# A change to a kernel

A Trainium2 kernel in Tile. Each change is traced through the code before it is run; then its result is given, and at the end why.

## The inputs

From the reference program:

~~~python
D_MODEL = 1024
BATCH = 1
SEQ = 256
DEPTH = 2
N_MIXERS = 2
N_REC_LAYERS = (DEPTH + 1) // 2
N_ATT_LAYERS = DEPTH // 2
EPS = 1e-6
D_RNN = D_MODEL
RG_BLOCKS = 4
RG_BW = D_RNN // RG_BLOCKS
CONV_W = 4
RG_C = 8.0
H_ATT = 16
D_QK = 64
D_V = 64
D_LAT = 128
H_IDX = 8
D_IDX = 64
TOPK_MAX = 256
Q_BLOCK = 128
ATT_SCALE = D_QK ** -0.5
IDX_W_SCALE = (H_IDX ** -0.5) * (D_IDX ** -0.5)
ATT_IN_SPLITS = [H_ATT * D_QK,
                 H_ATT * D_QK + D_LAT,
                 H_ATT * D_QK + D_LAT + H_IDX * D_IDX,
                 H_ATT * D_QK + D_LAT + H_IDX * D_IDX + D_IDX]
ATT_IN_DIM = ATT_IN_SPLITS[-1] + H_IDX
NUM_BUCKETS = 32
MAX_DISTANCE = 128
MAX_EXACT = NUM_BUCKETS // 2
D_FF = 4 * D_MODEL
DEPTH_2 = 1
GRID_W = 64
CTX_LEN = 256
D_BRANCH = D_MODEL // 2
NA_HEAD_DIM = 64
NA_HEADS = D_BRANCH // NA_HEAD_DIM
WIN_ROWS = 8
WIN_COLS = 16
Q_COLS = 16
BAND_COLS = min(Q_COLS + WIN_COLS, GRID_W)
SHORT_CONV_W = 3
CONF_CONV_W = 31
N_BRANCH = 3
NEG_INF = -1e30
def setup_inputs(seed=0):
    out = dict(first_inputs(seed))
    for name, value in second_inputs(seed + 1).items():
        if name != "x":
            out[name + "_2"] = value
    return out
def setup_inputs(seed=0):
    import zlib
    import numpy as np
    out = dict(_drawn_inputs(seed))
    spreads = {}
    factors = {'rec_b_a': 8.0,
     'rec_b_x': 8.0,
     'att_kv_norm_g': 7.488,
     'ctx_2': 2.742,
     'q_norm_g_2': 8.0,
     'k_norm_g_2': 8.0,
     'rpb_2': 52.912,
     'conv_conf_b_2': 8.0,
     'ln_conf_g_2': 5.851,
     'ln_conf_b_2': 25.811}
    for name, (base, spread) in spreads.items():
        noise = np.random.default_rng([zlib.crc32(name.encode()), seed]).standard_normal(out[name].shape)
        drawn = base * np.exp(spread * noise) if base else spread * noise
        out[name] = __import__('jax').numpy.asarray(drawn.astype(out[name].dtype))
    for name, factor in factors.items():
        out[name] = (out[name] * factor).astype(out[name].dtype)
    return out
~~~

## The kernel

This version passes the check below. Parts that the changes do not touch are left out, as marked.

~~~python
import math
from contextlib import ExitStack
import numpy as np
import concourse.bass as bass
import concourse.tile as tile
from concourse import mybir
from concourse._compat import with_exitstack
F32 = mybir.dt.float32
F32R = mybir.dt.float32r
BF = mybir.dt.bfloat16
AF = mybir.ActivationFunctionType
ALU = mybir.AluOpType
AX = mybir.AxisListType
PSUM = bass.MemoryType.PSUM
DRAM = bass.MemoryType.DRAM
BOFF = 3000
P = 128
S = 256
# ... lines 19 to 30 left out
LOWEST = -3e38
# ... lines 32 to 55 left out
def _constants():
    ident = np.eye(P, dtype=np.float32)
# ... lines 58 to 69 left out
    return ident, noncausal, onehot, win[:, ::-1]
# ... lines 71 to 76 left out
def _layout(i):
    i = {k: np.asarray(v) for k, v in i.items()}
    a = {}
    st = np.stack
    ident, noncausal, onehot, win = _constants()
    a["ident"], a["noncausal"], a["onehot"], a["win"] = ident, noncausal, onehot, win
# ... lines 83 to 95 left out
    a["vecs"] = np.concatenate([v[n] for n, _ in VEC_SPEC], axis=1)
# ... lines 97 to 117 left out
    hb = 512
    a["w_qkvz"] = st([_rows(w[:, c * hb:(c + 1) * hb], r * 256, 2) for c in (1, 2, 0, 3) for r in range(4)])
    a["w_cc"] = st([_cols_of(w, c * hb + P * j) for j in range(4) for c in (8, 9)]
                   + [_cols_of(w, 10 * hb + P * j) for j in range(4)])
    a["w_bb"] = st([_cols_of(w, c * hb + P * j) for j in range(4) for c in (5, 6, 4, 7)])
    a["w_gate"] = st([_cols_of(w, 11 * hb + b * D + 256 * jp + P * j)
# ... lines 124 to 135 left out
    return {k: np.ascontiguousarray(x) for k, x in a.items()}
class _Ctx:
    pass
def _tile_stack(ctx, tc, ins, out):
    nc = tc.nc
    K = _Ctx()
# ... lines 142 to 146 left out
    const = ctx.enter_context(tc.tile_pool(name="const", bufs=1))
# ... lines 148 to 156 left out
    def ps(name, tag="ps"):
        return psum.tile([P, 512], F32, name=name, tag=tag)
    xt = [act.tile([P, D], F32, name=f"x{t}") for t in range(2)]
    ident = const.tile([P, P], F32, name="ident")
    vecs = const.tile([P, NV], F32, name="vecs")
    nc.sync.dma_start(xt[0], ins["x"][0])
    nc.scalar.dma_start(ident, ins["ident"])
    nc.sync.dma_start(xt[1], ins["x"][1])
    nc.scalar.dma_start(vecs, ins["vecs"])
    def turned(o, src):
        return nc.tensor.transpose(o, src, ident)
    zero = const.tile([P, S], BF, name="zero")
    nc.vector.memset(zero, 0.0)
    warm_ps = psum.tile([P, 512], F32, name="warm_ps", tag="acc")
    def warm(n):
        for _ in range(n):
# ... lines 173 to 177 left out
    neg_half = const.tile([P, 1], F32, name="neg_half")
# ... lines 179 to 187 left out
    def wt_part(raw, hi, lo, src, sl):
        nc.sync.dma_start(raw[:, sl], src[:, sl])
        a = nc.scalar.activation(hi[:, sl], raw[:, sl], AF.Copy)
        wt.last = (nc.gpsimd if K.pool else nc.vector).tensor_sub(lo[:, sl], raw[:, sl], hi[:, sl].bitcast(F32))
# ... lines 192 to 203 left out
    def prod_a(o, c, xT, nk=KT, k0=0, col=0):
        for k in range(nk):
            mm3(o, [h[:, k0 + k, col * P:(col + 1) * P] for h in c], xT[k], k == 0, k == nk - 1)
# ... lines 207 to 212 left out
    def prod_rows(acc, src, k0, xk, first, last, order, late=False):
        c = [wt(src[k0 + k], 1) for k in range(2)]
        if late:
            for xi in range(2):
                for h, t in order:
                    for k in range(2):
                        for n, w in enumerate(c[k][:2 - xi]):
# ... lines 220 to 248 left out
    def rms_stat(src, scratch_name, power=neg_half, n=D):
        sq = sm.tile([P, D], F32, name="sq", tag="sq", bufs=1)
        s = sm.tile([P, 1], F32, name="ssq")
        nc.scalar.activation(sq[:, :n], src, AF.Square, accum_out=s)
        m = sm.tile([P, 1], F32, name="ms")
        nc.vector.tensor_scalar(m, s, 1.0 / n, EPS, op0=ALU.mult, op1=ALU.add)
# ... lines 255 to 257 left out
    def transposed(src, gname, order, w_next, mid, end):
# ... lines 259 to 262 left out
        def turn(t, half):
            b = banks[t, half] = ps("xT_ps")
            for i in range(4):
                k = 4 * half + i
                m = turned(b[:, i * P:(i + 1) * P], src[t][:, k * P:(k + 1) * P])
                if i == 0:
                    pin(m)
# ... lines 270 to 273 left out
        def highs(t, half):
            for k, sl, hi, lo in parts(t, half):
                pin(nc.scalar.activation(hi, sl, AF.Copy, scale=vec(gname, k)))
        def lows(t, half):
            for k, sl, hi, lo in parts(t, half):
                pin(nc.vector.scalar_tensor_tensor(lo, sl, vec(gname, k), hi.bitcast(F32),
# ... lines 280 to 284 left out
        turn(ta, 0)
        turn(ta, 1)
# ... lines 287 to 293 left out
        turn(tb, 0)
# ... lines 295 to 299 left out
        turn(tb, 1)
# ... lines 301 to 304 left out
    def transposed_first(x, gname, w, pool):
# ... lines 306 to 308 left out
        def mean_square(t):
            sq = sm.tile([P, D], F32, name="sq", tag="sq", bufs=1)
            s = sm.tile([P, 1], F32, name="ssq")
            pin(nc.scalar.activation(sq, x[t], AF.Square, accum_out=s))
            m = sm.tile([P, 1], F32, name="ms")
            pin(nc.vector.tensor_scalar(m, s, 1.0 / D, EPS, op0=ALU.mult, op1=ALU.add))
# ... lines 315 to 317 left out
        def normed(t, r):
            n = pool.tile([P, D], F32, name=f"xn{t}")
            K.normed = pin(nc.vector.tensor_scalar(n, x[t], r, None, op0=ALU.mult)).ins
            src.append(n)
# ... lines 322 to 326 left out
        for pr in range(KT // 2):
            b = ps("xT_ps")
# ... lines 329 to 332 left out
            banks.append(b)
        warm(WARM2)
        for pr, b in enumerate(banks):
            xh = act.tile([P, 2, S], F32R, name=f"xTh{2 * pr}")
            xl = act.tile([P, 2, S], F32R, name=f"xTl{2 * pr}")
            for j in range(2):
                pin(nc.scalar.activation(xh[:, j], b[:, j * S:(j + 1) * S], AF.Copy, scale=vec(gname, 2 * pr + j)))
# ... lines 340 to 344 left out
    def row_bcast(cols, name):
        b = ps("rb_ps")
        for t in range(2):
            m = nc.tensor.matmul(b[:, t * P:(t + 1) * P], cols[t].to_broadcast([P, P]), ident, start=True, stop=True)
# ... lines 349 to 355 left out
    def add_to_x(t, h):
        acc, scale = K.sums
        with tc.high_priority(offset=BOFF):
            sl = xt[t][:, h * 512:(h + 1) * 512]
            if scale is None:
                m = nc.vector.tensor_add(sl, sl, acc[t][h])
            else:
                m = nc.vector.scalar_tensor_tensor(sl, acc[t][h], scale[t], sl, op0=ALU.mult, op1=ALU.add)
            pin(m)
    def accs():
        return [[ps("acc_ps", "acc") for h in range(2)] for t in range(2)]
    def rec_layer():
        with tc.tile_pool(name="rec", bufs=2) as rp, tc.tile_pool(name="rec1", bufs=1) as r1:
            xT, first = transposed_first(xt, "mix0", ins["w_rec_in"][0], r1)
            def gate_constants():
# ... lines 371 to 382 left out
                eng.tensor_scalar(d, y, 2.0, None, op0=ALU.add)
# ... lines 384 to 391 left out
                eng.tensor_scalar(q, s2, 1.0 / 17, 1.0 / 15, op0=ALU.mult, op1=ALU.add)
                for m in (13, 11, 9, 7, 5, 3, 1):
                    eng.tensor_tensor(q, q, s2, op=ALU.mult)
                    eng.tensor_scalar(q, q, 1.0 / m, None, op0=ALU.add)
# ... lines 396 to 399 left out
                eng.tensor_tensor(sp4, q, ng, op=ALU.add)
                sp4n = r1.tile([P, 8], F32, name="sp4n")
                eng.tensor_scalar(sp4n, sp4, -1.0, None, op0=ALU.mult)
                hb = r1.tile([P, 16], F32, name="half_b")
                with tc.issue_after(rms_stat.last.ins):
                    eng.tensor_scalar(hb, vec("ba", 0, 16), 0.5, None, op0=ALU.mult)
                return sp4, sp4n, hb
            st = {}
            def phase1(n):
                b = ps("xr_ps", "ps" if n else "acc")
# ... lines 410 to 424 left out
                for j in range(2):
                    ct = 2 * n + j
                    nc.scalar.activation(xc[:, j], xr[:, j], AF.Identity, scale=vec("cw", 24 + ct),
                                         bias=vec("cb", ct))
                for j in range(2):
                    ct = 2 * n + j
                    for k in range(1, 4):
                        nc.vector.scalar_tensor_tensor(xc[:, j, k:], xr[:, j, :S - k], vec("cw", 8 * (3 - k) + ct),
                                                       xc[:, j, k:], op0=ALU.mult, op1=ALU.add)
                split(xc, hi, lo)
                st[n] = dict(xc=xc, hi=hi, lo=lo)
            def gate_rows(n):
                b = st[n]["g"] = ps("g_ps")
# ... lines 438 to 443 left out
            def phase2(n):
# ... lines 445 to 448 left out
                for m in range(2):
                    b = ps("ri_ps")
                    for j in range(2):
                        prod_a(b[:, j * S:(j + 1) * S], c, xk, nk=2, k0=m * 2, col=j)
                    pb.append(b)
# ... lines 454 to 457 left out
                for j in range(2):
                    ct = 2 * n + j
                    nc.scalar.activation(thr[:, j], pb[0][:, j * S:(j + 1) * S], AF.Tanh, scale=0.5,
                                         bias=hb[:, ct:ct + 1])
                    nc.scalar.activation(thi[:, j], pb[1][:, j * S:(j + 1) * S], AF.Tanh, scale=0.5,
                                         bias=hb[:, 8 + ct:9 + ct])
                    nc.scalar.activation(a[:, j], thr[:, j], AF.Exp, scale=sp4n[:, ct:ct + 1],
                                         bias=sp4n[:, ct:ct + 1])
                    nc.scalar.activation(tt[:, j], thr[:, j], AF.Tanh, scale=sp4[:, ct:ct + 1],
                                         bias=sp4[:, ct:ct + 1])
# ... lines 468 to 472 left out
                st["last"] = nc.vector.scalar_tensor_tensor(v[:, n], asq, 1.0, tt, op0=ALU.add, op1=ALU.mult)
                gx = r1.tile([P, 2, S], F32, name=f"gx{n}")
                nc.vector.scalar_tensor_tensor(gx, thi, 1.0, z["xc"], op0=ALU.add, op1=ALU.mult)
                z.update(a=a, gx=gx, beta=v[:, n])
            def roots():
                for n in range(4):
                    st["root"] = nc.scalar.activation(st["v"][:, n], st["v"][:, n], AF.Sqrt, scale=0.25)
                    behind(st["root"], st["last"])
            yT = {}
            def phase3(n):
# ... lines 483 to 487 left out
                for j in range(2):
                    nc.vector.tensor_tensor_scan(out=hs[:, j], data0=z["a"][:, j], data1=u[:, j], initial=0.0,
                                                 op0=ALU.mult, op1=ALU.add)
# ... lines 491 to 498 left out
            sp4, sp4n, hb = gate_constants()
# ... lines 500 to 507 left out
            for n in range(4):
                with tc.high_priority(offset=0):
# ... lines 510 to 516 left out
    def mlp(l, mt, hook):
# ... lines 518 to 530 left out
        def up_early(xT):
            first.append(ps("up_ps"))
            up_half(xT, [len(first) - 1], range(4))
        xT = transposed(xt, f"mlp{l}", order, lambda: ws.append(wt(w_up[1], KT)), up_early, up_early)
# ... lines 535 to 538 left out
        for t in range(2):
# ... lines 540 to 542 left out
            sc.append(r2)
        acc = accs()
        def up(g):
# ... lines 546 to 551 left out
            if 0 < g < 15:
                b = ps("up_ps")
# ... lines 554 to 558 left out
            for j in range(2):
                b = first[j] if g == 0 else ps("up_ps")
# ... lines 561 to 572 left out
        for g in range(16):
            cur = up(g)
            hook(g)
            if prev is not None and g < 15:
                down(g - 1, prev)
            if g < 15:
                prev = cur
        tail_rows(acc, ins[f"w_down{l}"], [(2 * g, [[m[:, k * S:(k + 1) * S] for m in hT] for k in range(2)])
                                          for g, hT in ((14, prev), (15, cur))])
        K.sums = acc, sc
    def att_layer():
        with tc.tile_pool(name="att", bufs=1) as a1, tc.tile_pool(name="att2", bufs=2) as a2:
            att_body(a1, a2)
    def att_body(a1, a2):
        K.pin = True
        c = [wt(ins["w_att_in"][0], 4)]
        cki = []
        def cki_rows(xT):
            if not cki:
                cki.append(ps("cki_ps"))
            t = len(cki) - 1
            o = cki[0][:, t * S:(t + 1) * S]
            for i in range(2):
                for k in range(KT):
                    xk = xT[k][i][:, t * P:(t + 1) * P]
                    for n, h in enumerate(c[k // 4][:2 - i]):
                        nc.tensor.matmul(o, xk, h[:, k % 4, :], start=i + k + n == 0, stop=i == 1 and k == KT - 1)
            cki.append(t)
        xT = transposed(xt, "mix1", (0, 1), lambda: c.append(wt(ins["w_att_in"][1], 4)), cki_rows, cki_rows)
        wq = [wt(ins["w_att_in"][2 + i], KT) for i in range(2)]
        K.pin = False
        rs = [rms_stat(xt[t], "r") for t in range(2)]
        b = cki[0]
        tz = a1.tile([P, 16, S], F32, name="tz")
        def load_tz(qs, after):
            for q in qs:
# ... lines 609 to 617 stand in the diff
        nc.vector.tensor_scalar(low[:, P:], noncausal, LOWEST, None, op0=ALU.mult)
        wis = []
        rB = row_bcast(rs, "rB")
        rB2 = rB[:, None, :].to_broadcast([P, 2, S])
        cks = []
        for t in range(2):
            v = a1.tile([P, 200], F32, name=f"cki{t}")
            nc.vector.tensor_scalar(v, b[:, t * S:t * S + 200], rs[t], None, op0=ALU.mult)
            rc = rms_stat(v[:, :P], "rc", n=P)
            kk = a2.tile([P, 2, 64], F32, name="ki2")
            nc.vector.tensor_copy(kk, v[:, None, P:P + 64].to_broadcast([P, 2, 64]))
            w = a1.tile([P, 8], F32, name=f"wi{t}")
            nc.vector.tensor_scalar(w, v[:, 192:200], IDX_W_SCALE, None, op0=ALU.mult)
            wis.append(w)
            cn = a2.tile([P, P], F32, name="cn")
            nc.vector.tensor_scalar(cn, v[:, :P], rc, None, op0=ALU.mult)
            cks.append((kk.rearrange("p a b -> p (a b)"), cn))
        K.pin = True
        wq += [wt(ins["w_att_in"][4 + i], KT) for i in range(2)]
        qiT = []
        def qi_pair(j, between=lambda: None):
            b = ps("qi_ps")
            for i in range(2):
                prod_a(b[:, i * S:(i + 1) * S], wq[2 * j + i], xT)
                if i == 0:
                    between()
            q = a1.tile([P, 2, S], F32, name=f"qiT{j}")
# ... lines 645 to 647 left out
        cT_ps = ps("cT_ps")
# ... lines 649 to 655 left out
        kiT = a1.tile([P, S], F32, name="kiT")
        cTh = a1.tile([P, S], F32R, name="cTh")
        cTl = a1.tile([P, S], F32R, name="cTl")
        qw = []
        def next_q():
            K.pool = len(qw) in (2, 3)
            qw.append(wt(ins["w_att_in"][6 + len(qw)], KT))
            K.pool = False
        def turned_c():
            turn_c()
            pin(nc.scalar.activation(kiT, cT_ps[:, S:], AF.Copy))
            pin(nc.scalar.activation(cTh, cT_ps[:, :S], AF.Copy, scale=vec("kvg")))
# ... lines 668 to 673 left out
        kT = []
        def k_part(j):
            b = ps("k_ps")
# ... lines 677 to 679 left out
            k = a1.tile([P, 2, S], F32, name=f"kT{j}")
            nc.scalar.activation(k.rearrange("p a b -> p (a b)"), b, AF.Copy)
            kT.extend([k[:, 0], k[:, 1]])
        vt = [a1.tile([P, D], F32, name=f"v{t}") for t in range(2)]
        def v_part(h):
            for t in range(2):
                b = ps("v_ps")
# ... lines 687 to 691 left out
        msk = []
        def scores(t):
            nk = P * (t + 1)
            sc = [a1.tile([P, nk], F32, name=f"score{t}_{i}") for i in range(2)]
            prev = low[:, S - nk:]
            hb = 512 // nk
            parts = []
            for g in range(8 // hb):
                b = ps("sc_ps")
                par, base = g % 2, (g // 2) * 2 * hb
                hl = [base + par + 2 * j for j in range(hb)]
                o = par * 64
                for j, h in enumerate(hl):
                    nc.tensor.matmul(b[:, j * nk:(j + 1) * nk], qiT[h // 2][o:o + 64, t * P:(t + 1) * P],
                                     kiT[o:o + 64, :nk], start=True, stop=True)
                r = a2.tile([P, 512], F32, name="sc_r")
                rl = nc.scalar.activation(r, b, AF.Relu)
                if t == 0:
                    load_tz((2 * g, 2 * g + 1), rl)
                for j, h in enumerate(hl):
                    pin(nc.vector.scalar_tensor_tensor(sc[0], r[:, j * nk:(j + 1) * nk], wis[t][:, h:h + 1], prev,
                                                       op0=ALU.mult, op1=ALU.add))
                    prev = sc[0]
                yield
            for rd in range(8):
                mx = a2.tile([P, 8], F32, name="top8")
                pin(nc.vector.max(out=mx, in_=sc[rd % 2]))
# ... lines 719 to 725 stand in the diff
            pin(nc.vector.scalar_tensor_tensor(dg, sc[0][:, nk - P:], TAKEN_CUT, noncausal,
                                               op0=ALU.is_gt, op1=ALU.max))
            pin(nc.vector.tensor_scalar(m[:, nk - P:], dg, NEG, None, op0=ALU.mult))
            msk.append(m)
        qT = []
        def q_half(i):
            if i == len(qw):
                next_q()
            if i % 2 == 0:
                q_half.b = ps("q_ps", "acc")
            b = q_half.b
            j = i % 2
            prod_a(b[:, j * S:(j + 1) * S], qw[i], xT)
            if j:
                q = a1.tile([P, 2, S], F32, name=f"qT{i // 2}")
                m = nc.vector.scalar_tensor_tensor(q, b.rearrange("p (j s) -> p j s", j=2), 0.125, rB2,
                                                   op0=ALU.mult, op1=ALU.mult)
                if K.pin:
                    pin(m)
                qT.extend([q[:, 0], q[:, 1]])
        oTh = [a1.tile([P, 4, S], F32R, name=f"oT_hi{hf}") for hf in range(2)]
        oTl = [a1.tile([P, 4, S], F32R, name=f"oT_lo{hf}") for hf in range(2)]
        class Group:
# ... lines 749 to 781 stand in the diff
            pp = ps("pT_ps")
            for j in range(len(hl)):
                for kt in range(t + 1):
                    turned(pp[:, j * nk + kt * P:j * nk + (kt + 1) * P],
                           sl[:, j, kt * P:(kt + 1) * P])
            pT = a2.tile([P, len(hl), nk], F32, name="pT", tag="pT", bufs=3)
            with tc.high_priority(offset=QOFF):
                if it % 2:
                    nc.scalar.activation(pT.rearrange("p a b -> p (a b)"), pp, AF.Copy)
                else:
                    nc.vector.tensor_copy(pT.rearrange("p a b -> p (a b)"), pp)
            return pT
        def weigh(gr, it, sl, hl, pT):
            hf, t = gr.hf, gr.t
            if gr.o is None:
                gr.o = ps("o_ps")
            for j, h in enumerate(hl):
                c = hf * 512 + h * 64
                for kt in range(t + 1):
                    m = nc.tensor.matmul(gr.o[:, h * 64:(h + 1) * 64], pT[:, j, kt * P:(kt + 1) * P],
                                         vt[kt][:, c:c + 64], start=kt == 0, stop=kt == t)
                    if j == 0 and kt == 0:
                        tc.keep_in_program_order(m)
            gr.left -= 1
            if gr.left == 0:
                rd = a2.tile([P, 8], F32, name="rden")
                nc.vector.reciprocal(rd, gr.den)
                ob = a2.tile([P, 8, 64], F32, name="o_sb")
                nc.vector.tensor_mul(ob, gr.o.rearrange("p (h d) -> p h d", h=8),
                                     rd[:, :, None].to_broadcast([P, 8, 64]))
                gr.ob = ob
                done.append(gr)
        done = []
        def finish():
            while done:
                gr = done.pop(0)
                hf, t = gr.hf, gr.t
                oT_ps = ps("oT_ps")
                for j in range(4):
                    m = turned(oT_ps[:, j * P:(j + 1) * P],
                               gr.ob[:, 2 * j:2 * j + 2].rearrange("p h d -> p (h d)"))
                    if j == 0:
                        tc.keep_in_program_order(m)
                split(oT_ps.rearrange("p (j s) -> p j s", j=4), oTh[hf][:, :, t * P:(t + 1) * P],
                      oTl[hf][:, :, t * P:(t + 1) * P])
        accl = []
        oc = {}
        def out_step(g, h, t):
            if not accl:
                accl.append(accs())
            if g not in oc:
                oc[g] = [wt(ins["w_att_o"][2 * g + k], 1) for k in range(2)]
            for k in range(2):
                kk = 2 * (g % 2) + k
                prod_b(accl[0][t][h], oc[g][k], 0, h, [m[g // 2][:, kk] for m in (oTh, oTl)], t,
                       g == 0 and k == 0, g == 3 and k == 1)
        def units(*fs):
            return [lambda f=f, a=a: f(*a) for f, *a in fs]
        def run(steps, n=1):
            for _ in range(n):
                next(steps, None)
        s0, s1 = scores(0), scores(1)
        run(s0, 2)
        next_q()
        for _ in range(4):
            run(s1)
            run(s0)
        q_half(0)
        next_q()
        run(s0)
        run(s1)
        K.pool = True
        uv = wt(ins["w_att_ukv"][1], 1)
        K.pool = False
        run(s0)
        run(s1)
        q_half(1)
        for _ in range(2):
            run(s0)
            run(s1)
        run(s0)
        q_half(2)
        q_half(3)
        v_part(0)
        next_q()
        run(s1, 5)
        K.pin = False
# ... lines 869 to 895 stand in the diff
        K.sums = accl[0], None
    def t5_bias_rows(const):
        rb = const.tile([NBKT, 16], F32, name="rel_bias")
        nc.gpsimd.dma_start(rb, ins["rel_bias"])
        oh = const.tile([NBKT, TZW], F32, name="onehot")
        nc.gpsimd.dma_start(oh, ins["onehot"])
        b = ps("t5_ps")
        nc.tensor.matmul(b[:16, :TZW], rb, oh, start=True, stop=True)
        r = const.tile([16, TZW], F32, name="t5_sb")
        nc.vector.tensor_copy(r, b[:16, :TZW])
        rows = dram.tile([16, TZW], F32, name="t5_rows")
        nc.gpsimd.dma_start(rows, r)
        return rows
    ada = {}
    def ada_start():
        cond = vec("cond", 0, 16)
        th = sm.tile([P, 16], F32, name="silu_t", bufs=1)
        behind(nc.scalar.activation(th, cond, AF.Tanh, scale=0.5), wt.last)
        nc.vector.scalar_tensor_tensor(th, th, 1.0, cond, op0=ALU.add, op1=ALU.mult)
        nc.vector.tensor_scalar(th, th, 0.5, None, op0=ALU.mult)
        ada.update(sc=th, ad=const.tile([P, 16, 2], F32, name="ada"))
    def ada_steps(pool):
        rows = []
        yield
        for n in range(2):
            c = pool.tile([P, D], F32, name=f"ada_c{n}", bufs=1)
            behind(nc.gpsimd.dma_start(c, ins["crow"][n].to_broadcast([P, D])), K.last)
            th = pool.tile([P, D], F32, name="ada_t", bufs=1)
            behind(nc.scalar.activation(th, c, AF.Tanh, scale=0.5), K.last)
            nc.vector.scalar_tensor_tensor(c, th, 1.0, c, op0=ALU.add, op1=ALU.mult)
            rows.append(c)
        yield
        dot = pool.tile([P, 16, 2], F32, name="ada_dot", bufs=1)
        for j in range(16):
            raw = raw_tile(ins["w_adaT"][j])
            for n in range(2):
                with tc.high_priority(offset=-DOT):
                    nc.vector.tensor_tensor_reduce(out=th, in0=raw, in1=rows[n], op0=ALU.mult, op1=ALU.add,
                                                   scale=1.0, scalar=0.0, accum_out=dot[:, j, n:n + 1])
            if j < 15:
                yield
        nc.vector.scalar_tensor_tensor(ada["ad"], dot, 0.5, vec("bada", 0, 16)[:, :, None].to_broadcast([P, 16, 2]),
                                       op0=ALU.mult, op1=ALU.add)
        yield
    def gate_steps(b1):
# ... lines 941 to 944 left out
        for k in range(KT):
            yield
            nc.vector.scalar_tensor_tensor(acc, raw_tile(ins["w_adag"][k]), ada["sc"][:, 2 * k:2 * k + 1], acc,
                                           op0=ALU.mult, op1=ALU.add)
    def ada_vectors():
        ad = ada["ad"]
        mod = []
        for n in range(2):
            g = const.tile([P, 8], F32, name=f"mod_g{n}")
            nc.vector.scalar_tensor_tensor(g, ad[:, 8:16, n], 1.0, vec("ng", 0, 8), op0=ALU.add, op1=ALU.mult)
            sh = const.tile([P, 8], F32, name=f"mod_s{n}")
            nc.vector.tensor_copy(sh, ad[:, 0:8, n])
            mod.append((g, sh))
        return mod
    def modulated(src, mod, tiles, scratch):
        out_t = []
        for _ in modulated_steps(src, mod, tiles, scratch, out_t):
            pass
        return out_t
    def modulated_steps(src, mod, tiles, scratch, out_t):
        g, sh = mod
        for pr in range(KT // 2):
            b = ps("mT_ps")
# ... lines 968 to 973 left out
            for j in range(2):
                k = 2 * pr + j
                nc.scalar.activation(f[:, j], b[:, j * S:(j + 1) * S], AF.Identity, scale=g[:, k:k + 1],
                                     bias=sh[:, k:k + 1])
# ... lines 978 to 981 left out
    def block2_early(b1, b2, early):
        mod = ada_vectors()
        fgB = b1.tile([P, D], F32, name="fg_row", tag="yT_hi2")
        behind(nc.sync.dma_start(fgB, ins["fgrow"].to_broadcast([P, D])), K.last)
# ... lines 986 to 990 left out
        for rl in range(2):
            behind(nc.sync.dma_start(nb[rl * 64:(rl + 1) * 64, :8 * NBH],
                                     bass.AP(tensor=rp.tensor, offset=rp.offset + 241 + rl * 64,
                                             ap=[[1, 64], [960, 8], [1, NBH]])), K.last)
        nc.vector.memset(nb[:, 8 * NBH:], 0.0)
        for q in range(4):
            sl = nb[:, q * 768:(q + 1) * 768].rearrange("p (a b) -> p a b", b=64)
            nc.vector.tensor_tensor(sl, sl, win[:, None, :].to_broadcast([P, 12, 64]), op=ALU.add)
        def nb_ap(t, h):
            o = h * NBH + 2 * t * 64
            a = nb[:, o:o + S]
            return bass.AP(tensor=a.tensor, offset=a.offset + S - 1,
# ... lines 1003 to 1005 left out
        for t in range(2):
# ... lines 1007 to 1010 left out
            cx.append(c)
        def shared(i, dt, name):
            return b1.tile([P, 2, S], dt, name=name, tag=f"sh{i}")
        hcT = []
        early.append((hcT, nb_ap, win, fgB, shared, mod))
# ... lines 1016 to 1018 left out
    def block2(b1, b2, early):
# ... lines 1020 to 1024 left out
        def banks(tag):
            return [ps("pj_ps", tag) for t in range(2)]
# ... lines 1027 to 1031 left out
        def square(src, s):
            sq = sm.tile([P, D], F32, name="sq", tag="sq", bufs=1)
            pin(nc.scalar.activation(sq, src, AF.Square, accum_out=s))
        def norm_steps(t):
# ... lines 1036 to 1045 left out
            pin(nc.vector.tensor_scalar(m, s[0], 1.0 / D, EPS, op0=ALU.mult, op1=ALU.add))
# ... lines 1047 to 1051 left out
            pin(nc.vector.tensor_scalar(m, m, 1.0 / D, EPS, op0=ALU.mult, op1=ALU.add))
# ... lines 1053 to 1058 left out
            K.cx.append((xm, xs, r0))
            yield
        def turn_mod(t):
            g, sh = mod[0]
            xm = K.cx[t][0]
            for half in range(2):
                b = ps("mT_ps")
# ... lines 1066 to 1071 left out
                for i in range(4):
                    k = 4 * half + i
                    pin(nc.scalar.activation(f[:, i], b[:, i * P:(i + 1) * P], AF.Identity, scale=g[:, k:k + 1],
                                             bias=sh[:, k:k + 1]))
# ... lines 1076 to 1081 left out
        kctx = banks("ps")
        K.pin = True
        n0, n1 = norm_steps(0), norm_steps(1)
        def ctx_rows(r):
            kw.append(wt(ins["w_qkvz"][r], 2))
# ... lines 1087 to 1103 left out
        cw.append(wt(ins["w_cc"][1], KT))
        K.pin = False
        for t, (xm, xs, r0) in enumerate(K.cx):
            nc.vector.tensor_scalar(xt[t], xs, r0, None, op0=ALU.mult)
        def half_tanh_mul(src, name):
            th = b2.tile(list(src.shape), F32, name=name, tag="s1", bufs=6)
            nc.scalar.activation(th, src, AF.Tanh, scale=0.5)
            nc.vector.scalar_tensor_tensor(th, th, 1.0, src, op0=ALU.add, op1=ALU.mult)
            return th
        def pair(src, i, ws=None):
            b = ps("z_ps", "acc")
            if ws is None:
# ... lines 1116 to 1124 left out
        hw = const.tile([P, 124], F32, name="half_ccw")
        with tc.issue_after(K.normed):
            nc.vector.tensor_scalar(hw, vec("ccw", 0, 124), 0.5, None, op0=ALU.mult)
        ones = const.tile([P, P], F32, name="ones")
        nc.vector.memset(ones, 1.0 / 512)
        half = const.tile([P, P], F32, name="half")
        nc.vector.memset(half, 0.5)
        qgs = const.tile([P, 1], F32, name="qgs")
        with tc.issue_after(K.normed):
            nc.vector.tensor_scalar(qgs, vec("qg"), 0.125, None, op0=ALU.mult)
        def head_stat(b):
# ... lines 1136 to 1139 left out
            nc.vector.tensor_scalar(s, s, 1.0 / 64, EPS, op0=ALU.mult, op1=ALU.add)
            r = b2.tile([P, 8], F32, name="hn_r")
            nc.gpsimd.tensor_tensor(r, s, neg_half.to_broadcast([P, 8]), op=ALU.pow)
            return b, r
        def head_scale(br, dst, t, gcol):
            b, r = br
            n = b2.tile([P, 8, 64], F32, name="hn_n", tag="s2", bufs=8)
            with tc.issue_after(wt.last.ins):
                nc.vector.tensor_mul(n, b.rearrange("p (h d) -> p h d", h=8), r[:, :, None].to_broadcast([P, 8, 64]))
# ... lines 1149 to 1151 left out
        for j in range(4):
# ... lines 1153 to 1157 left out
            nc.scalar.activation(th, b[:, S:], AF.Tanh, scale=0.5)
            nc.vector.scalar_tensor_tensor(u[:, 15:15 + S], th, 1.0, b[:, :S], op0=ALU.add, op1=ALU.mult)
            cu.append(u)
# ... lines 1161 to 1166 left out
        def conv_steps():
            for j in range(4):
                u = cu[j]
                a = b1.tile([P, S], F32, name=f"cc_a{j}")
                yield nc.vector.tensor_scalar(a, u[:, :S], hw[:, j:j + 1], vec("ccb", j), op0=ALU.mult, op1=ALU.add)
                for k in range(1, 31):
                    t = nc.vector.scalar_tensor_tensor(a, u[:, k:k + S], hw[:, 4 * k + j:4 * k + j + 1], a,
                                                       op0=ALU.mult, op1=ALU.add)
                    if k == 30:
                        cc.append(a)
                    yield t
        conv = conv_steps()
        def taps_on(n, after):
            for i in range(n):
                t = next(conv, None)
                if t is not None:
                    behind(t, after)
        def head_T(n, dst, t, gcol):
            tp = ps("hn_ps")
            for j in range(4):
                turned(tp[:, j * P:(j + 1) * P], n[:, 2 * j:2 * j + 2].rearrange("p h d -> p (h d)"))
            nc.scalar.activation(dst[:, :, t * P:(t + 1) * P], tp.rearrange("p (j s) -> p j s", j=4), AF.Copy,
                                 scale=gcol)
        kT = b1.tile([P, 4, S], F32, name="na_kT")
        qT = b1.tile([P, 4, S], F32, name="na_qT")
# ... lines 1192 to 1195 left out
        ns += [head_scale(stats[t], kT, t, vec("kg")) for t in range(2)]
        bk = [banks("acc"), banks("ps")]
# ... lines 1198 to 1204 left out
        for s in (0, 1):
            for t in range(2):
                v = b1.tile([P, 512], F32, name=f"na_v{s}{t}")
                nc.scalar.activation(v, bk[s][t], AF.Copy)
                vv.append(v)
# ... lines 1210 to 1214 left out
        ns = [head_scale(stats[t], qT, t, qgs) for t in range(2)]
        csz = []
        for i in range(2):
# ... lines 1218 to 1220 left out
            nc.scalar.activation(thf, b, AF.Tanh, scale=0.5)
            nc.vector.scalar_tensor_tensor(thf, thf, 1.0, b, op0=ALU.add, op1=ALU.mult)
# ... lines 1223 to 1226 left out
        def na_soft(t, h):
            if h == 0:
                dens.append(b2.tile([P, 8], F32, name="na_den"))
            o, pr = 64 * (h % 2), h // 2
            b = ps("na_l")
            q = qT[o:o + 64, pr, t * P:(t + 1) * P]
            nc.tensor.matmul(b[:, :S], q, kT[o:o + 64, pr], start=True, stop=True)
            nc.tensor.matmul(b[:, S:], q, kcT[o:o + 64, pr], start=True, stop=True)
            mx = b2.tile([P, 1], F32, name="na_mx")
            s = b2.tile([P, 512], F32, name="na_s", tag="s2", bufs=8)
            nc.vector.tensor_tensor_reduce(out=s.rearrange("p (a b) -> p a b", a=2),
                                           in0=b.rearrange("p (a b) -> p a b", a=2), in1=nb_ap(t, h),
                                           op0=ALU.add, op1=ALU.max, scale=1.0, scalar=LOWEST, accum_out=mx)
            nm = b2.tile([P, 1], F32, name="na_nm")
            nc.vector.tensor_scalar(nm, mx, -1.0, None, op0=ALU.mult)
            na_soft.last = nc.scalar.activation(s, s, AF.Exp, bias=nm, accum_out=dens[t][:, h:h + 1])
            return s
        def na_turn(s, h):
            pp = ps("na_pT")
            for kt in range(4):
                turned(pp[:, kt * P:(kt + 1) * P], s[:, kt * P:(kt + 1) * P])
            pT = b2.tile([P, 4, P], F32, name="na_p", tag="s2", bufs=8)
            pf = pT.rearrange("p a b -> p (a b)")
# ... lines 1250 to 1253 left out
            return pT
        def na_weigh(t, h, pT):
            if h == 0:
                ops.append(ps("na_o"))
            o_ps = ops[t]
            for kt in range(4):
                m = nc.tensor.matmul(o_ps[:, h * 64:(h + 1) * 64], pT[:, kt], vv[kt][:, h * 64:(h + 1) * 64],
# ... lines 1261 to 1263 left out
            if h == 7:
# ... lines 1265 to 1267 left out
                nc.vector.tensor_mul(ob, o_ps.rearrange("p (h d) -> p h d", h=8),
                                     rd[:, :, None].to_broadcast([P, 8, 64]))
                obs.append(ob)
        by = {}
        def bb_first(j):
# ... lines 1273 to 1281 left out
            for k in range(1, 3):
                nc.vector.scalar_tensor_tensor(y, u[:, k:k + S], vec("csw", 4 * k + j), y, op0=ALU.mult, op1=ALU.add)
# ... lines 1284 to 1292 left out
        def na_z():
# ... lines 1294 to 1296 left out
            for t in range(2):
                th = b2.tile([P, 512], F32, name="na_z", tag="s2", bufs=8)
                nc.scalar.activation(th, bk[0][t], AF.Tanh, scale=0.5)
                nc.vector.scalar_tensor_tensor(th, th, 1.0, bk[0][t], op0=ALU.add, op1=ALU.mult)
                zz.append(th)
        gts = []
        def gate_pair(i):
# ... lines 1304 to 1307 left out
            nc.scalar.activation(th.rearrange("p a b -> p (a b)"), b, AF.Tanh, scale=0.5)
            gts.append(th)
# ... lines 1310 to 1313 left out
        items = [(t, h) for t in range(2) for h in range(8)]
        pend = None
        for t, h in items:
            s = na_soft(t, h)
            if pend is not None:
                pT = na_turn(pend[2], pend[1])
                if fill:
                    fill.pop(0)()
                na_weigh(*pend[:2], pT)
                taps_on(5, na_soft.last)
            pend = (t, h, s)
        na_weigh(*pend[:2], na_turn(pend[2], pend[1]))
        for f in fill:
            f()
        for _ in conv:
            pass
        for t in range(2):
            obf = obs[t].rearrange("p h d -> p (h d)")
            nc.vector.scalar_tensor_tensor(obf, obf, 0.5, zz[t], op0=ALU.mult, op1=ALU.mult)
            tp = ps("na_oT")
# ... lines 1334 to 1338 left out
        for h in range(2):
            b = ps("gate_ps")
            nc.tensor.matmul(b, half, ada["gate"][:, h * 512:(h + 1) * 512], start=True, stop=True)
            nc.scalar.activation(gate[:, h * 512:(h + 1) * 512], b, AF.Copy)
        b = ps("mu_ps")
        for j in range(4):
            nc.tensor.matmul(b[:, :S], ones, cc[j], start=j == 0, stop=j == 3)
        bv = ps("var_ps")
# ... lines 1347 to 1355 left out
        nc.vector.tensor_scalar(va, va, EPS, None, op0=ALU.add)
        rs = sm.tile([P, 2], F32, name="ln_r")
        nc.gpsimd.tensor_tensor(rs, va, neg_half.to_broadcast([P, 2]), op=ALU.pow)
        rB = row_bcast([rs[:, 0:1], rs[:, 1:2]], "rB")
        hl = const.tile([P, 8], F32, name="half_ln")
        with tc.issue_after(K.normed):
            nc.vector.tensor_scalar(hl, vec("lng", 0, 8), 0.5, None, op0=ALU.mult)
        for j in range(4):
            nc.vector.tensor_mul(cc[j], cc[j], rB)
            th = b2.tile([P, S], F32, name="cc_th", tag="s1", bufs=6)
            nc.scalar.activation(th, cc[j], AF.Tanh, scale=hl[:, j:j + 1], bias=hl[:, 4 + j:5 + j])
            nc.vector.tensor_scalar(cc[j], cc[j], vec("lng", j), vec("lnb", j), op0=ALU.mult, op1=ALU.add)
            nc.vector.scalar_tensor_tensor(th, th, 1.0, cc[j], op0=ALU.add, op1=ALU.mult)
# ... lines 1369 to 1373 left out
        for hf in range(2):
            ms = [b1.tile([P, 2, S], F32, name=f"m{jp}", tag=("na_v10", "na_v11", "na_v00", "na_v01")[2 * hf + jp]) for jp in range(2)]
            for br in range(3):
                for jp in range(2):
                    c = wt(ins["w_bout"][2 * (3 * hf + br) + jp], 4)
                    b = ps("mg_ps")
                    for j in range(2):
                        for k in range(4):
                            col = j * P
                            mm3(b[:, j * S:(j + 1) * S], [h[:, k, col:col + P] for h in c],
                                [h[:, k] for h in yTs[br]], k == 0, k == 3)
                    g = gts[3 * (2 * hf + jp) + br]
                    bv = b.rearrange("p (a b) -> p a b", a=2)
                    dst = ms[jp] if br == 0 else g
                    nc.vector.scalar_tensor_tensor(dst, g, 1.0, bv, op0=ALU.add, op1=ALU.mult)
                    if br:
                        nc.vector.tensor_add(ms[jp], ms[jp], g)
            for jp in range(2):
                hi, lo = xtile(2 * hf + jp)
                split(ms[jp], hi, lo)
                prod_rows(acc, ins["w_o"], 2 * (2 * hf + jp), [[m[:, k] for m in (hi, lo)] for k in range(2)],
                          hf == 0 and jp == 0, hf == 1 and jp == 1, HT)
        for h in range(2):
            for t in range(2):
                sl = slice(h * 512, (h + 1) * 512)
                f = b2.tile([P, 512], F32, name="fin", tag="s2", bufs=8)
# ... lines 1400 to 1407 stand in the diff
        def hook0(g):
            if g == 0:
                K.steps = ada_steps(mp)
            if g == 2:
                K.t5_rows = t5_bias_rows(mp)
                K.noncausal = const.tile([P, P], F32, name="noncausal")
                behind(nc.gpsimd.dma_start(K.noncausal, ins["noncausal"]), K.last)
            next(K.steps, None)
            if g in (5, 8, 11):
                next(K.steps, None)
        mlp(0, lambda name, dt: mp.tile([P, 2 * S], dt, name=name), hook0)
    att_layer()
    with tc.tile_pool(name="blk", bufs=1) as b1, tc.tile_pool(name="blk2", bufs=2) as b2:
        early = []
        def hook1(g):
            if g == 3:
                K.gen = block2_early(b1, b2, early)
                K.gsteps = gate_steps(b1)
            if g >= 3:
                next(K.gen, None)
            if g >= 6:
                next(K.gsteps, None)
        mlp(1, lambda name, dt: b2.tile([P, 2 * S], dt, name=name, tag="s2", bufs=8), hook1)
        block2(b1, b2, early[0])
@with_exitstack
def kernel_body(ctx: ExitStack, tc: tile.TileContext, ins, out):
    _tile_stack(ctx, tc, ins, out)
def kernel(**inputs):
# ... lines 1436 to 1439 left out
    for name, a in _layout(inputs).items():
# ... lines 1441 to 1448 left out
~~~

## The check

Each version is built for the chip and then run in the instruction-level simulator with its race detector on. The run must end, and the outputs must be finite and agree with the reference within bounds. A version can fail by a data race, a semaphore race, a deadlock, NaN or inf, wrong values, a read of memory that it has not written, or a refusal by the build. The simulator fills memory that was never written with NaN and refuses most reads of bytes that still belong to an earlier tile. Tile gives a tile its slot at its first write; tiles of one tag take their slots in the order in which the code first writes them, while other ready work may be reordered; a deadlock over slots is found when the kernel is built. The race detector takes semaphore waits and drains, with what follows from them, as order. Queue order serves between TensorE's matmuls and transposes, except in the row-tile case below; on another engine it does not order a compute instruction's write after an earlier compute instruction's read, whatever the distance. It also counts as data races, when nothing orders them, two engines on one PSUM bank and 32-partition quadrant, reads included; two matmuls from different row tiles of one tiling mode into one bank and quadrant; and two Pool instructions in which different Q7 cores both read or both write the same 16 partitions, the cores being counted from each operand's start partition. A wait on an engine's compute instruction covers its earlier compute instructions. Most reads of SBUF or PSUM bytes last written under another tensor's name are refused, padding included.

## Change 1, to the kernel above

~~~diff
--- before.py
+++ after.py
@@ -609,9 +609,6 @@
                 behind(nc.gpsimd.dma_start(tz[:, 4 * q:4 * q + 4],
                                            bass.AP(tensor=K.t5_rows.tensor, offset=K.t5_rows.offset + 1 + 4 * q * TZW,
                                                    ap=[[1, P], [TZW, 4], [1, S]])), after)
-        def tz_rev(h, nk):
-            a = tz[:, h, :nk]
-            return bass.AP(tensor=a.tensor, offset=a.offset + nk - 1, ap=[a.ap[0], [-1, nk]])
         noncausal = K.noncausal
         low = a1.tile([P, S], F32, name="low")
         nc.vector.memset(low[:, :P], 0.0)
@@ -719,7 +716,7 @@
                 pin(nc.vector.match_replace(out=sc[(rd + 1) % 2], in_to_replace=mx, in_values=sc[rd % 2],
                                             imm_value=TAKEN))
                 yield
-            m = a1.tile([P, nk], BF, name=f"msk{t}")
+            m = a1.tile([P, nk], F32, name=f"msk{t}")
             if t:
                 pin(nc.vector.tensor_scalar(m[:, :P], sc[0][:, :P], TAKEN_CUT, NEG, op0=ALU.is_gt, op1=ALU.mult))
             dg = a2.tile([P, P], F32, name="dg")
@@ -749,33 +746,41 @@
             def __init__(self, hf, t):
                 self.hf, self.t, self.o, self.left = hf, t, None, None
                 self.den = a2.tile([P, 8], F32, name="den")
-        def soft(gr, it):
+        def soft(gr, it0):
             hf, t = gr.hf, gr.t
             nk = P * (t + 1)
             hb = 512 // nk
-            par, base = it % 2, (it // 2) * 2 * hb
-            hl = [base + par + 2 * j for j in range(hb)]
-            o = 64 * par
-            b = ps("l_ps")
-            mx = a2.tile([P, 4], F32, name="l_mx", bufs=4)
-            sl = a2.tile([P, hb, nk], F32, name="l_s", tag="l_s", bufs=3)
-            for j, h in enumerate(hl):
-                hp = 4 * hf + h // 2
-                r = b[:, j * nk:(j + 1) * nk]
-                nc.tensor.matmul(r, identb, msk[t], start=True, stop=False)
-                nc.tensor.matmul(r, qT[hp][o:o + 64, t * P:(t + 1) * P], kT[hp][o:o + 64, :nk],
-                                 start=False, stop=True)
-            for j, h in enumerate(hl):
-                r = b[:, j * nk:(j + 1) * nk]
-                nc.vector.tensor_tensor_reduce(out=sl[:, j], in0=r, in1=tz_rev(8 * hf + h, nk),
-                                               op0=ALU.add, op1=ALU.max, scale=1.0, scalar=LOWEST,
-                                               accum_out=mx[:, j:j + 1])
-            nm = a2.tile([P, 4], F32, name="l_nm", bufs=4)
-            nc.vector.tensor_scalar(nm[:, :hb], mx[:, :hb], -1.0, None, op0=ALU.mult)
-            for j, h in enumerate(hl):
-                nc.scalar.activation(sl[:, j], sl[:, j], AF.Exp, bias=nm[:, j:j + 1],
-                                     accum_out=gr.den[:, h:h + 1])
-            return sl, hl
+            base = it0 * hb
+            got = []
+            for par in range(2):
+                mb = a2.tile([P, hb, nk], F32, name="l_mb", tag="l_mb", bufs=4)
+                a = tz[:, 8 * hf + base + par, :nk]
+                nc.gpsimd.tensor_tensor(mb, bass.AP(tensor=a.tensor, offset=a.offset + nk - 1,
+                                                    ap=[a.ap[0], [2 * S, hb], [-1, nk]]),
+                                        msk[t][:, None, :].to_broadcast([P, hb, nk]), op=ALU.add)
+                got.append((ps("l_ps"), mb, [base + par + 2 * j for j in range(hb)]))
+            for j in range(hb):
+                for par in range(2):
+                    o = 64 * par
+                    b, _, hl = got[par]
+                    hp = 4 * hf + hl[j] // 2
+                    nc.tensor.matmul(b[:, j * nk:(j + 1) * nk], qT[hp][o:o + 64, t * P:(t + 1) * P],
+                                     kT[hp][o:o + 64, :nk], start=True, stop=True)
+            outs = []
+            for b, mb, hl in got:
+                mx = a2.tile([P, 4], F32, name="l_mx", bufs=4)
+                sl = a2.tile([P, hb, nk], F32, name="l_s", tag="l_s", bufs=4)
+                for j, h in enumerate(hl):
+                    nc.vector.tensor_tensor_reduce(out=sl[:, j], in0=b[:, j * nk:(j + 1) * nk], in1=mb[:, j],
+                                                   op0=ALU.add, op1=ALU.max, scale=1.0, scalar=LOWEST,
+                                                   accum_out=mx[:, j:j + 1])
+                nm = a2.tile([P, 4], F32, name="l_nm", bufs=4)
+                nc.vector.tensor_scalar(nm[:, :hb], mx[:, :hb], -1.0, None, op0=ALU.mult)
+                for j, h in enumerate(hl):
+                    nc.scalar.activation(sl[:, j], sl[:, j], AF.Exp, bias=nm[:, j:j + 1],
+                                         accum_out=gr.den[:, h:h + 1])
+                outs.append((sl, hl))
+            return outs
         def turn(gr, it, sl, hl):
             t = gr.t
             nk = P * (t + 1)
@@ -869,27 +874,30 @@
         plan = {1: units((q_half, 4)), 2: units((k_part, 2), (k_part, 3)), 3: units((q_half, 5)),
                 4: units((v_part, 1)), 6: units((q_half, 6)), 7: units((q_half, 7))}
         for n in range(4):
-            plan[8 + n] = units(*[(out_step, n // 2, n % 2, t) for t in range(2)])
-        plan[12] = units(*[(out_step, 2, h, 1) for h in range(2)])
-        plan[13] = units((out_step, 3, 0, 1))
+            plan[9 + n] = units(*[(out_step, n // 2, n % 2, t) for t in range(2)])
+        plan[13] = units(*[(out_step, 2, h, 1) for h in range(2)])
         items = []
         for hf, t in ((0, 0), (0, 1), (1, 1), (1, 0)):
             gr = Group(hf, t)
             gr.left = 4 if t else 2
             items += [(gr, it) for it in range(gr.left)]
-        pend = None
-        for n in range(14):
-            cur = None
+        pend = []
+        for n in range(0, 14, 2):
+            cur = []
             if n < 12:
-                cur = (*items[n], *soft(*items[n]))
-            if pend is not None:
-                pT = turn(*pend)
-            for f in plan.get(n, ()):
-                f()
-            finish()
-            if pend is not None:
-                weigh(*pend, pT)
+                gr, it = items[n]
+                cur = [(gr, it + i, *sh) for i, sh in enumerate(soft(gr, it))]
+            for i in range(2):
+                if pend:
+                    pT = turn(*pend[i])
+                for f in plan.get(n + i, ()):
+                    f()
+                finish()
+                if pend:
+                    weigh(*pend[i], pT)
             pend = cur
+        out_step(3, 0, 1)
+        finish()
         out_step(3, 1, 1)
         K.tail = tail_chunks(accl[0], [(oc[g][k], [m[1][:, 2 * (g % 2) + k] for m in (oTh, oTl)])
                                        for g in (2, 3) for k in range(2)], 0)
@@ -1400,8 +1408,6 @@
                 nc.vector.tensor_mul(f, acc[t][h], gate[:, sl])
                 nc.vector.tensor_add(f, f, xt[t][:, sl])
                 nc.sync.dma_start(out[0, t * P:(t + 1) * P, sl], f)
-    identb = const.tile([P, P], BF, name="identb")
-    nc.vector.tensor_copy(identb, ident)
     rec_layer()
     with tc.tile_pool(name="mlp0", bufs=2) as mp:
         ada_start()
~~~

### Trace

1. Hunks in diff order.
 - `tz_rev` is removed.
 - `msk{t}` goes from BF to F32 (512 and 1024 bytes per partition, was 256 and 512).
 - `soft` now handles an even/odd pair. It adds the tag `l_mb` (4 slots of 2 KiB), widens `l_s` from 3 to 4 slots, takes two `l_ps` banks at once, adds one Pool add per parity, drops the `identb` matmul, and returns two `(sl, hl)`.
 - The driver loop steps by 2. The `out_step` plan moves by one place, and `out_step(3, 0, 1)` and a `finish()` follow the loop.
 - `identb` is removed.

2. Head indices. The old form was `base = (it // 2) * 2 * hb`; the new one is `it0 * hb` with even `it0`, which gives the same number. For t=0, hb=4 and nk=128: it0=0 gives heads 0,2,4,6 and 1,3,5,7. For t=1, hb=2 and nk=256: it0=0 gives 0,2 and 1,3; it0=2 gives base 4, so 4,6 and 5,7. Group lengths are 2, 4, 4, 2, so pairs at n=0,2,4,6,8,10 never straddle a group.

3. Does the hand-built `tz` pattern stay in its row? It starts at head `8*hf+base+par`, element nk-1, and steps `2*S`=512 elements per j and -1 inside. The worst case is hf=1, t=0, par=1: start head 9, j=3 reaches head 15, the last of 16. The inner run goes from nk-1 to 0. Partitions come from dim 0 alone, and the later steps remain inside the 4096-element row. `load_tz` is called with q 0,1 then 2,3 in `scores(0)`, so all 16 heads are written under the name `tz` earlier in code.

4. Is the Pool add legal? `mb`, `tz` and `msk` are all SBUF tensors in F32, and shapes are `[P, hb, nk]` with the mask broadcast at step 0. No PSUM operand is given to Pool, which the Trainium skill's GPSIMD reference forbids. Both adds start at partition 0 over 128 partitions, so every Q7 core keeps its own 16. The cross-core conflict does not arise. The mask is a DVE result and `tz` a DMA result; both are tiles whose accesses are tracked, so waits are generated.

5. Is the mask finished before the first `soft`? `s0` needs 2+8 yields and one more `next`: runs 2+4+1+1+2+1 = 11. `s1` needs 4+8+1 = 13: 4+1+1+2+5 = 13. Both appends occur, `msk[0]` first. For t=1 `m[:, :P]` and `m[:, nk-P:]` cover all 256 columns; for t=0 the latter covers all 128.

6. Arithmetic. Before: PSUM held mask plus qk, and `tz` was added by the reduce. Now PSUM holds qk and `in1` is `tz+mask`. The sum is the same up to fp32 rounding. A large negative NEG swallows the small terms in either form and exp gives 0.

7. PSUM accumulation. Each l matmul has `start=True, stop=True` into its own nk columns. A later start clears only has_written bits, not data, and no l region accumulates across matmuls. Losing the `identb` partner therefore leaves no dangling `start=False`.

8. Row tiles. The interleave alternates o=0 and o=64, which are different row tiles and could be in flight together. Do they meet in one bank? `got[par]` holds a separate `ps("l_ps")` for each parity, so row tile 0 writes only bank A and row tile 64 only bank B. A bank's earlier owner has been released by its reader before the first new write. The DVE reduce against a later matmul of the same bank is serialized by the bank tracking, with all matmuls ahead in code.

9. `ps` slots. `transposed_first` collects KT//2 = 4 banks before using them, which points to at least 4 slots. The worst place here is n=6: the open `gr.o` of group (0,1) plus two `l_ps`, so 3. During turn, the `l_ps` tiles can be freed by reduces that need only earlier work, then `pT_ps` and `oT_ps` are transient. `k_part` and `v_part` take transient ones. No cycle is found.

10. `l_s` slots, four. n=0 takes 1,2 and n=2 takes 3,4. `turn(*pend[0])` and `turn(*pend[1])` at n=2 free 1,2 before n=4 needs them. With three slots the pair at n=2 would have stuck on a later turn; `bufs=4` closes it. `l_mb` tiles are read by reduces of the same call. `l_mx` and `l_nm` take two per call from 4.

11. `den` in `a2`: its shared size of two is not printed beyond `bufs=2` for that pool. Group 3 first writes it at n=6; group 1 released at n=2, group 2 still live: two. Group 4 at n=10 follows group 2's last weigh at n=6. All eight columns are filled: 2 items × 4 heads or 4 × 2.

12. q and k supplies. n=6 wants hp 4,5: `q_half(5)` at place 3 and `k_part(2)` at place 2. n=8 wants hp 6,7: `q_half(7)` sits at place 7, which is n=6, i=1, before `soft` at n=8. `v_part(1)` at place 4 precedes the first hf=1 weigh at n=8.

13. Output order. Group (0,0) completes at n=2,i=1 and is finished at n=4. Group (0,1) completes at n=6,i=1 and is finished at n=8,i=0. The first `out_step`, place 9, is n=8,i=1, and reads both t of hf=0: just in time. The old place 8 would have run ahead of that `finish()`. Group (1,1) completes at n=10,i=1 and is finished at n=12,i=0; place 13 reads hf=1, t=1. After the loop `out_step(3, 0, 1)` reads it too, then `finish()` handles (1,0) before `tail_chunks`. For t=1 each h gets g=0,1,2,3; t=0 gets 0,1 and then the tail. The `wt` calls keep their order.

14. `acc` banks: `q_half(6)`/`(7)` share one, read by the DVE op at place 7; `accs()` first asks for four at place 9. No overlap persists.

15. Tuples: `(gr, it + i, sl, hl)` fits `turn`, and `weigh` adds `pT`. At n=0 `pend` is empty and nothing is turned; at n=12 `cur` is empty.

16. Space. Growth is 8 KiB `l_mb` + 2 KiB `l_s` + 768 bytes of masks, less 256 for `identb`: about 10.5 KiB. Many pool tiles are left out, so the total cannot be formed. No other printed use of `identb` or `tz_rev` remains.

17. Weighing. No printed line yields a fault. The riskiest new access is the out-projection reading `oTh[0]`, closed by `plan[9 + n]` after the n=8 `finish()`. The next is the paired row tiles, closed by one bank per parity. The residual doubt is SBUF space for 10.5 KiB, which would be a build refusal. The forecast is a pass.

Verdict before the run: it passes the check (chance of passing: 82 in 100).

### Result

The version passed the check.

## Why change 1 passed

A near version read memory that it had not written, or went out of bounds:

~~~text
RuntimeError: Attempt to read data for sbuf tensor oT_hi0_3402 (id: 559) accessed memory that's potentially conflicting with
  - xc0_249 (line 422, id: 36)
~~~

From that version to this one:

~~~diff
--- before.py
+++ after.py
@@ -875,7 +875,6 @@
                 4: units((v_part, 1)), 6: units((q_half, 6)), 7: units((q_half, 7))}
         for n in range(4):
-            plan[8 + n] = units(*[(out_step, n // 2, n % 2, t) for t in range(2)])
-        plan[12] = units(*[(out_step, 2, h, 1) for h in range(2)])
-        plan[13] = units((out_step, 3, 0, 1))
+            plan[9 + n] = units(*[(out_step, n // 2, n % 2, t) for t in range(2)])
+        plan[13] = units(*[(out_step, 2, h, 1) for h in range(2)])
         items = []
         for hf, t in ((0, 0), (0, 1), (1, 1), (1, 0)):
@@ -883,5 +882,5 @@
             gr.left = 4 if t else 2
             items += [(gr, it) for it in range(gr.left)]
-        pend, nxt = [], 0
+        pend = []
         for n in range(0, 14, 2):
             cur = []
@@ -898,4 +897,6 @@
                     weigh(*pend[i], pT)
             pend = cur
+        out_step(3, 0, 1)
+        finish()
         out_step(3, 1, 1)
         K.tail = tail_chunks(accl[0], [(oc[g][k], [m[1][:, 2 * (g % 2) + k] for m in (oTh, oTl)])
~~~

Pairing moves the last `weigh` of a group later, relative to the places of `plan`. Within a place the order is `plan`, then `finish()`, then `weigh`.

Items 4 and 5, the end of group (0,1), are weighed in the pass n=6, so `finish()` writes the t=1 half of `oTh[0]` at n=8, i=0. The near version had `plan[8 + n]`, so `out_step(0, 0, 1)` ran in that same place ahead of `finish()`. Its message fits: `oT_hi0` was read while its bytes were still those of `xc0`. The first such read is likely that call, as the t=0 half was written at n=4. `plan[9 + n]` puts the call at i=1, after the write.

Two more places depended on the same edit (not run separately). Group (1,1) is finished at n=12, i=0, but the near version placed `out_step(2, h, 1)` there first. Group (1,0) is weighed at n=12, i=1, so only the new `finish()` after the loop writes its half before `tail_chunks`.

The kernel before the change weighed one place after `soft`, so its finishes fell at 3, 7, 11 and 13, and `plan[8]`, `plan[12]` and the tail were safe.

The deciding rule, that most reads of SBUF or PSUM bytes last written under another tensor's name are refused, comes from the check's description and the message.

On a chip. No chip run of this version is shown, and a pass in the simulator leaves that open.

The trace in hindsight. The forecast was right. Step 13 decided it: it ran the finishes by hand (n=4, n=8, n=12, then after the loop) and saw that "The old place 8 would have run ahead of that `finish()`", which is the near version's fault. Recounted and agreeing: 11 and 13 `next` calls, last head 15, and growth of 10.5 KiB.

Step 10's claim that with three slots the pair "would have stuck" was a guess (not run): the freeing transposes do not depend on the new `l_s` tile, and ready work may be reordered. Steps 6, 9 and 16 leaned on left-out lines: the value of NEG, the PSUM pool's size and the SBUF total. The pass settles the space doubt and the slots in this build.

To carry over. When a software-pipelined loop is changed to handle items in pairs, recompute for each group the place where its last result is written, compare it with every scheduled reader in the same place and after the loop, and check that the last group is still drained.
